# A change to a kernel

A Trainium2 kernel in Tile. Each change is traced through the code before it is run; then its result is given, and at the end why.

## The inputs

From the reference program:

~~~python
D_MODEL = 1024
BATCH = 1
SEQ = 512
DEPTH = 2
DEC_BATCH = 8
DEC_SEQ = 4
PAST_LEN = 4096
PAGE_SIZE = 128
N_MIXERS = 2
N_RWKV_LAYERS = (DEPTH + 1) // 2
N_MLSTM_LAYERS = DEPTH // 2
RW_HEAD = 64
RW_HEADS = D_MODEL // RW_HEAD
RW_DECAY_LORA = 64
RW_AAA_LORA = 64
RW_GATE_LORA = 160
RW_GN_EPS = 64e-5
ML_HEADS = 8
ML_DV = D_MODEL // ML_HEADS
ML_DK = ML_DV // 2
ML_QK = ML_HEADS * ML_DK
ML_CONV = 4
ML_CHUNK = 64
ML_IN = 2 * ML_QK + ML_HEADS * ML_DV + D_MODEL + 2 * ML_HEADS
D_FF = 2816
NORM_EPS = 1e-6
RW_NAMES = ('rw_mu', 'rw_wr', 'rw_wk', 'rw_wv', 'rw_wo', 'rw_w0', 'rw_w1', 'rw_w2', 'rw_a0', 'rw_a1', 'rw_a2',
            'rw_g1', 'rw_g2', 'rw_k_k', 'rw_k_a', 'rw_r_k', 'rw_gn_w', 'rw_gn_b')
ML_NAMES = ('ml_w_in', 'ml_b_if', 'ml_conv_w', 'ml_conv_b', 'ml_norm_w', 'ml_w_out')
kernel_name = 'rwkv7_mlstm_macaron_step'
~~~

The reference program's inputs, by name, type and shape:

~~~text
x_prompt: float32 [1, 512, 1024]
x_sample: float32 [8, 4, 1024]
state_rwkv_S: float32 [1, 8, 16, 64, 64]
state_rwkv_shift: float32 [1, 8, 1024]
state_mlstm_C: float32 [1, 8, 8, 128, 64]
state_mlstm_n: float32 [1, 8, 8, 64]
state_mlstm_m: float32 [1, 8, 8]
state_mlstm_conv: float32 [1, 8, 3, 1024]
norm_ffa: float32 [2, 1024]
ffa_wg: float32 [2, 1024, 2816]
ffa_wu: float32 [2, 1024, 2816]
ffa_wd: float32 [2, 2816, 1024]
norm_mix: float32 [2, 1024]
norm_ffb: float32 [2, 1024]
ffb_wg: float32 [2, 1024, 2816]
ffb_wu: float32 [2, 1024, 2816]
ffb_wd: float32 [2, 2816, 1024]
rw_mu: float32 [1, 6, 1024]
rw_wr: float32 [1, 1024, 1024]
rw_wk: float32 [1, 1024, 1024]
rw_wv: float32 [1, 1024, 1024]
rw_wo: float32 [1, 1024, 1024]
rw_w0: float32 [1, 1024]
rw_w1: float32 [1, 1024, 64]
rw_w2: float32 [1, 64, 1024]
rw_a0: float32 [1, 1024]
rw_a1: float32 [1, 1024, 64]
rw_a2: float32 [1, 64, 1024]
rw_g1: float32 [1, 1024, 160]
rw_g2: float32 [1, 160, 1024]
rw_k_k: float32 [1, 1024]
rw_k_a: float32 [1, 1024]
rw_r_k: float32 [1, 16, 64]
rw_gn_w: float32 [1, 1024]
rw_gn_b: float32 [1, 1024]
ml_w_in: float32 [1, 1024, 3088]
ml_b_if: float32 [1, 16]
ml_conv_w: float32 [1, 4, 1024]
ml_conv_b: float32 [1, 1024]
ml_norm_w: float32 [1, 1024]
ml_w_out: float32 [1, 1024, 1024]
norm_final: float32 [1024]
~~~

## The kernel

This version passes the check below. Parts that the changes do not touch are left out, as marked.

~~~python
import math
from contextlib import ExitStack, contextmanager
import numpy as np
import concourse.bass as bass
import concourse.tile as tile
from concourse import mybir
F32 = mybir.dt.float32
F32R = mybir.dt.float32r
F16 = mybir.dt.float16
AF = mybir.ActivationFunctionType
ALU = mybir.AluOpType
PSUM = bass.MemoryType.PSUM
DRAM = bass.MemoryType.DRAM
P = 128
D = 1024
KT = 8
FT = 22
TP = 512
NB = 8
NS = 4
TS = NB * NS
TT = TP + TS
# ... lines 23 to 28 stand in the diff
NX = 4
WW = 512
NW = 4
FILL = {0: 4, 1: 4, 2: 1, 3: 4, 5: 3, 14: 3}
FILL2 = {5: 3, 6: 3, 9: 4}
PARTS = (slice(0, HA), slice(HA, TT))
NPAIR = 8
ND = NPAIR // 2
NA2 = 10
CH = 64
# ... lines 39 to 63 left out
def const_arrays():
# ... lines 65 to 84 left out
    sm = np.ones((P, HB), f)
# ... lines 86 to 89 left out
    ss, tt = (i % 32)[:, None], np.arange(32)[None]
# ... lines 91 to 121 left out
def pack(names):
    cols, at, parts = {}, 0, []
# ... lines 124 to 188 left out
    for n, (_, arr) in PACKS.items():
# ... lines 190 to 193 left out
def give_back(o):
    y = o["yT"].reshape(D, TT).T
    yp = y[:TP].reshape(1, TP, D)
    ys = y[TP:].reshape(NB, NS, D)
    sh = o["o_shift"].reshape(P, KT, 9).transpose(2, 1, 0).reshape(9, D)
    pS = o["pS"].reshape(8, 2, 64, 64).transpose(0, 1, 3, 2).reshape(1, 1, 16, 64, 64)
    sS = o["sS"].reshape(8, 2, 64, NB, 64).transpose(3, 0, 1, 4, 2).reshape(1, NB, 16, 64, 64)
    pcn = o["pCN"].reshape(8, 64, 129)
    scn = o["sCN"].reshape(8, 2, 64, 4, 129).transpose(3, 1, 0, 2, 4).reshape(NB, 8, 64, 129)
    cv = o["o_conv"].reshape(P, 8, 9, 3).transpose(2, 3, 1, 0).reshape(9, 3, D)
    m = o["o_m"].T
    r = (yp, ys, pS, sh[:1].reshape(1, 1, D), pcn[:, :, :128].transpose(0, 2, 1).reshape(1, 1, 8, 128, 64),
         pcn[:, :, 128].reshape(1, 1, 8, 64), m[:1].reshape(1, 1, 8), cv[:1].reshape(1, 1, 3, D),
         sS, sh[1:].reshape(1, NB, D), scn[..., :128].transpose(0, 1, 3, 2).reshape(1, NB, 8, 128, 64),
         scn[..., 128].reshape(1, NB, 8, 64), m[1:].reshape(1, NB, 8), cv[1:].reshape(1, NB, 3, D))
    return tuple(np.ascontiguousarray(q, dtype=np.float32) for q in r)
class Shift:
    def __init__(self, d, by):
# ... lines 212 to 217 stand in the diff
        self.n = 0
# ... lines 219 to 224 stand in the diff
    def local(self, tag, bufs, shape, dt=F32):
        self.n += 1
        return self.lp.tile(shape, dt, tag=tag, name=f"{tag}_{self.n}", bufs=bufs)
    def unit(self, tag, bufs, dt=F32):
        return self.local(tag, bufs, [P, TT], dt)
    def a2(self, dt=F32):
        return self.tile("a2", NA2, [P, 2, TT], dt)
    def t1(self, w=HB):
        return self.tile("t1", NT1, [P, HB])[:, :w]
    def bank(self, tag, bufs, dt=F32):
        self.n += 1
        return self.psum.tile([P, 512], dt, tag=tag, name=f"{tag}_{self.n}", bufs=bufs)
    def ps(self):
        return self.bank("ps", self.nps)
    def sm(self):
# ... lines 240 to 277 left out
        self.eps, self.gneps, self.one = cs[:, 0:1], cs[:, 1:2], cs[:, 2:3]
# ... lines 279 to 281 left out
    def weight(self, ap):
        w = ap.shape[-1]
        raw, self.early = self.early, None
        if raw is None:
            raw = self.tile("wr", 3, [P, 1024])
            self.nc.sync.dma_start(raw[:, :w], ap)
        parts = []
        for c in range(0, w, WW):
            n = min(WW, w - c)
            parts.append([self.tile(t, NW, [P, WW], F32R)[:, :n] for t in ("wh", "wl")])
            self.split(*parts[-1], raw[:, c:c + n])
        def part(c):
            q, b = divmod(c.start, WW)
            return [t[:, b:b + c.stop - c.start] for t in parts[q]]
        return part
    def split(self, dst_h, dst_l, src):
# ... lines 298 to 306 stand in the diff
            ps = self.ps()[:mw, :hs.stop - hs.start]
            for k in range(KT):
                c = slice(k * mw, (k + 1) * mw)
                self.mm3(ps, *wt(c), xs[k][0][:, hs], xs[k][1][:, hs], k == 0, k == KT - 1)
            evac(i, hs, ps)
    def squares(self, k, hs, acc):
        sq = acc if k == 0 else self.t1(hs.stop - hs.start)
        self.S.activation(sq, self.x[k][:, hs], AF.Square)
        if k:
            self.V.tensor_tensor(acc, acc, sq, op=ALU.add)
    def factor(self, ps, rs, keep=False):
# ... lines 318 to 323 left out
    def norm_factor(self, rs, ps, keep=False):
        ps = ps[:, :rs.shape[-1]]
        self.T.matmul(ps, self.ones, rs, start=True, stop=True)
        self.factor(ps, rs, keep)
    def norm_split(self, g, parts=PARTS):
        ts = [self.a2(F32R) for _ in range(KT)]
        rs = [self.tile("rms", 2, [P, HB])[:, :hs.stop - hs.start] for hs in parts]
# ... lines 331 to 341 left out
    def ffn(self, name, g, parts=PARTS):
        xs, rs = self.norm_split(g, parts)
        hs_ = []
        lo_, hi_ = parts[0].start, parts[-1].stop
        parts = [(hs, slice(hs.start - lo_, hs.stop - lo_), hs.stop - hs.start) for hs in parts]
        for m in range(FT):
# ... lines 348 to 350 left out
            for i, (hs, ds, w_) in enumerate(parts):
                pg, pu = self.ps(), self.ps()
# ... lines 353 to 368 left out
        for m in range(KT):
# ... lines 370 to 372 left out
            def part(b, i, w):
                hs, ds, w_ = parts[i]
# ... lines 375 to 389 left out
    def hm(self, w, tag="hm"):
        return self.local(tag, self.nhm[tag], [P, HB], F32R)[:, :w]
    def ffn_units(self, name, g, i, groups=(0, 8, 15, FT)):
        V, S, G = self.V, self.S, self.G
        hs = PARTS[i]
        w_ = hs.stop - hs.start
        xs = []
        rs = self.tile("rms", 2, [P, HB])[:, :w_]
        h = {}
        def start():
            for k in range(KT):
                early = i == 0 and k < NX
                xs.append([self.local("xs", 2 * NX, [P, HA], F32R) if early else self.rk(i, F32R) for _ in range(2)])
            self.split_scaled(g, hs, xs)
            for k in range(KT):
# ... lines 405 to 424 stand in the diff
            for k in range(k0, k1):
                c = slice((k - k0) * P, (k - k0 + 1) * P)
                self.mm3(ps[:, :w_], *wt(c), h[k][0], h[k][1], k == k0, k == k1 - 1)
# ... lines 428 to 435 stand in the diff
        def unit(i, hs):
            if not wt:
                wt.append(self.weight(ap))
            ps = self.ps()[:, :hs.stop - hs.start]
            n = ap.shape[-1] // P
            for k in range(n):
                x = xs[k]
                self.mm3(ps, *wt[0](slice(k * P, (k + 1) * P)), x[0][:, hs], x[1][:, hs], k == 0, k == n - 1)
            evac(i, hs, ps)
        return [lambda i=i, hs=hs: unit(i, hs) for i, hs in enumerate(PARTS)]
    def project_units(self, name, ys, half):
        units = []
        for m in range(KT):
            def evac(i, hs, ps, m=m):
                self.V.tensor_tensor(self.x[m][:, hs], ps, self.x[m][:, hs], op=ALU.add)
# ... lines 451 to 453 left out
    def final(self):
        rs = [self.tile("rms", 2, [P, HB])[:, :hs.stop - hs.start] for hs in PARTS]
        with self.tc.high_priority(2000):
# ... lines 457 to 459 left out
            for i, hs in enumerate(PARTS):
# ... lines 461 to 463 left out
                for k0 in range(0, KT, per):
                    ks = range(k0, min(KT, k0 + per))
                    y = self.a2().rearrange("p a b -> p (a b)")[:, :len(ks) * w].rearrange("p (k t) -> p k t", k=len(ks))
                    for k in ks:
                        t, x, g = y[:, k - k0], self.x[k][:, hs], self.vec("nfin", k)
                        if k % 3 == 0:
                            self.S.activation(t, x, AF.Copy, scale=g)
                            self.G.tensor_tensor(t, t, rs[i], op=ALU.mult)
                        else:
                            self.V.scalar_tensor_tensor(t, x, g, rs[i], op0=ALU.mult, op1=ALU.mult)
                    self.nc.sync.dma_start(self.o["yT"][k0:ks.stop].rearrange("k p t -> p k t")[:, :, hs], y)
    def rwkv(self, before=None, after=None):
        with self.scope("rw", nps=1):
            lp = self.lp
            self.rp = lambda tag, bufs, shape, dt=F32: self.in_pool(lp, tag, bufs, shape, dt)
            self.load_pack("c_rw", self.rp)
            self.load_pack("c_scan", self.rp)
            with self.tc.tile_pool(name="spill", bufs=1, space=DRAM) as dp:
# ... lines 482 to 488 stand in the diff
                    self.rwkv_setup()
                    first, second = self.rwkv_first(0)
                    self.todo = self.ffn_units(*before, 1, (0, 4, 8, 12, 16, 19, FT))
                    self.step()
                    for q, f in enumerate(first):
# ... lines 494 to 507 stand in the diff
                    self.todo += second
                    self.rwkv_slots(10, 16)
# ... lines 510 to 516 stand in the diff
                    self.todo += self.rwkv_out(1)
                    self.step(len(self.todo))
    def step(self, n=1):
        for f in self.todo[:n]:
            f()
        del self.todo[:n]
    def in_pool(self, pool, tag, bufs, shape, dt=F32):
        self.n += 1
        return pool.tile(shape, dt, tag=tag, name=f"{tag}_{self.n}", bufs=bufs)
    @staticmethod
    def by_seq(t):
        return t.rearrange("p (b t) -> p b t", t=NS)
# ... lines 529 to 532 left out
        nc, V, S = self.nc, self.V, self.S
# ... lines 534 to 545 left out
        self.xl = self.local("xl", 1, [P, KT])
# ... lines 547 to 554 left out
    def rwkv_norm(self, i):
        nc, V, S = self.nc, self.V, self.S
# ... lines 557 to 559 left out
        rs = self.tile("rms", 2, [P, HB])[:, :hs.stop - hs.start]
# ... lines 561 to 580 left out
        for k, d in enumerate(self.dx):
# ... lines 582 to 585 left out
            else:
                sub(d[:, 0:1], self.xl[:, k:k + 1], xn[:, 0:1])
                ds, xs = self.by_seq(d[:, HA:]), self.by_seq(xn[:, HA:])
                sub(ds[:, :, 1:], xs[:, :, :NS - 1], xs[:, :, 1:])
                sub(ds[:, :, 0], self.sh0[:, k, :], xs[:, :, 0])
    def rwkv_mix(self, c, i):
        V, S = self.V, self.S
        r = []
        for k, d in enumerate(self.dx):
            xn = self.x[k][:, PARTS[i]]
            h, l = [self.hm(xn.shape[-1], "mx") for _ in range(2)]
            m = self.local("m", 3, [P, HB])[:, :xn.shape[-1]]
            V.scalar_tensor_tensor(m, d, self.vec("mu", c * 8 + k), xn, op0=ALU.mult, op1=ALU.add)
            S.copy(h, m)
            (self.G if k % 2 else V).tensor_tensor(l, m, h.bitcast(F32), op=ALU.subtract)
            r.append((h, l))
        return r
    def part_dense(self, w, ps, xs, mw=P, first=True, last=True):
        for k in range(KT):
            c = slice(k * mw, (k + 1) * mw)
            self.mm3(ps, *w(c), xs[k][0], xs[k][1], first and k == 0, last and k == KT - 1)
    def rwkv_project(self, n, c, i):
        hs = PARTS[i]
        xs = []
        def unit(m):
            ps = self.bank("pd", 2)[:, :hs.stop - hs.start]
            self.part_dense(self.weight(self.a["r_w" + n][m]), ps, xs)
            if n == "v":
                t = self.v[i][m]
# ... lines 615 to 621 stand in the diff
        w = hs.stop - hs.start
        xs = {}
        def mix(c):
            xs[c] = self.rwkv_mix(c, i)
        def unit(n, c, mw, rows, dst):
            ps = self.bank("pd", 2)[:mw, :w]
            self.part_dense(self.weight(self.a[n][0]), ps, xs[c], mw)
            t = self.t1(HB)[rows, :w]
            if c == 1:
                e = self.t1(HB)[rows, :w]
                self.act(e, ps[rows], AF.Exp, scale=-2.0)
                self.G.tensor_scalar(e, e, 1e18, None, op0=ALU.min)
                self.act(t, e, AF.Ln, bias=self.one[:t.shape[0]])
                self.act(t, t, AF.Exp, scale=-1.0)
                self.V.tensor_scalar(e, e, -1.0, 1.0, op0=ALU.mult, op1=ALU.add)
                self.V.tensor_tensor(t, t, e, op=ALU.mult)
            elif c == 4:
                S.copy(t, ps[rows])
            else:
                self.sigmoid(t, ps[rows])
            if dst is None:
                hi = self.hm(w, "mx")
                S.copy(hi[:96], t)
                S.copy(self.hg3[:32, hs], t[:32])
                self.V.tensor_tensor(self.hg3[32:64, hs], t[32:64], hi[32:64].bitcast(F32), op=ALU.subtract)
                S.copy(self.hg3[64:96, hs], t[64:96])
            else:
                self.split(dst[rows, 0, hs], dst[rows, 1, hs], t)
# ... lines 650 to 661 stand in the diff
        if self.last is not None:
            self.after(self.pre, self.last)
    def sigmoid(self, out, in_):
        self.act(out, in_, AF.Exp, scale=-1.0)
        self.G.tensor_scalar(out, out, 1e18, None, op0=ALU.min)
        self.act(out, out, AF.Ln, bias=self.one[:out.shape[0]])
        self.act(out, out, AF.Exp, scale=-1.0)
# ... lines 669 to 673 left out
    def act(self, out, in_, func, **kw):
        r = self.S.activation(out, in_, func, **kw)
        if func in (AF.Exp, AF.Ln):
            self.after(r, self.pre)
# ... lines 678 to 711 stand in the diff
        ys = [self.y[i][k] for k in range(KT)]
        def unit(m):
            self.nc.sync.dma_start(self.x[m][:, hs], self.saved[m][:, hs])
            ps = self.bank("pd", 2)[:, :w]
            self.part_dense(self.weight(self.a["r_wo"][m]), ps, ys)
            self.V.tensor_tensor(self.x[m][:, hs], ps, self.x[m][:, hs], op=ALU.add)
        return [lambda m=m: unit(m) for m in range(KT)]
    def low_rank(self, tag, ap):
        w = ap.shape[-1]
        raw = self.raw[:, :w]
        hi, lo = [self.rp(tag + t, 1, [P, w], F32R) for t in "hl"]
# ... lines 723 to 730 stand in the diff
        r, k, v, hwa = self.r[i][j], self.k[i][j], self.v[i][j], self.hwa
        ch, sq_ = self.by_chunk, lambda t: self.by_seq(t[:, HA:w])
        der = self.der
        swa = self.rp("swa", 1, [P, 2, HB])[:, :, :w]
# ... lines 735 to 740 stand in the diff
        V.tensor_scalar(swa, swa, 1e18, None, op0=ALU.min)
        self.act(swa, swa, AF.Ln, bias=self.one)
        self.act(swa, swa, AF.Exp, scale=-1.0)
        sw, a = swa[:, 0], swa[:, 1]
        V.tensor_tensor_scan(sw, self.scanm[:, :w], sw, 0.0, op0=ALU.mult, op1=ALU.add)
        p = xa[:, :w]
        self.act(p, sw, AF.Exp, scale=-DECAY)
        ip = sw
# ... lines 749 to 754 stand in the diff
        self.act(q, q, AF.Ln)
        self.act(q, q, AF.Exp, scale=-0.5)
# ... lines 757 to 759 left out
        S.activation(f, a, AF.Identity, scale=self.vec("ka", j), bias=der[:, j:j + 1])
        G.tensor_tensor(k, k, f, op=ALU.mult)
        G.tensor_tensor(a, kn, a, op=ALU.mult)
        xc, arc = [xa[:, o:o + 512].rearrange("p (c x t) -> p c x t", x=2, t=CH) for o in (0, 512)]
        V.scalar_tensor_tensor(arc[:, :, 0, 1:], ch(kn)[:, :, 1:], -1.0, ch(p)[:, :, :CH - 1], op0=ALU.mult, op1=ALU.mult)
        V.tensor_scalar(arc[:, :, 0, 0], ch(kn)[:, :, 0], -1.0, None, op0=ALU.mult)
        V.tensor_tensor(arc[:, :, 1, :], ch(r), ch(p), op=ALU.mult)
        pc = self.rp("pend", 6, [P, 12])
        S.copy(pc[:, :4], ch(p)[:, :, CH - 1])
        xs = ars = None
        if i:
            xs, ars = [self.rp(n, 6, [P, 2 * TS]).rearrange("p (x t) -> p x t", t=TS) for n in ("xs_", "ars")]
            ars0 = self.by_seq(ars[:, 0, :])
            V.scalar_tensor_tensor(ars0[:, :, 1:], sq_(kn)[:, :, 1:], -1.0, sq_(p)[:, :, :NS - 1], op0=ALU.mult, op1=ALU.mult)
            V.tensor_scalar(ars0[:, :, 0], sq_(kn)[:, :, 0], -1.0, None, op0=ALU.mult)
            V.tensor_tensor(ars[:, 1, :], r[:, HA:], p[:, HA:], op=ALU.mult)
            S.copy(pc[:, 4:], sq_(p)[:, :, NS - 1])
        for h in range(2):
            for slot, src in ((1 - h, a), (h, k)):
# ... lines 779 to 787 stand in the diff
        h16 = lambda tag, w=W: self.rp(tag, 1, [P, w], F16)
        q8 = lambda t: t[:, :W].rearrange("p (q t) -> p q t", q=8)
        q4 = lambda t: t[:, :W].rearrange("p (a c t) -> p a c t", a=2, c=4)
        wide = lambda m: m.unsqueeze(1).to_broadcast([P, 8, m.shape[-1]])
        em = lambda l: self.em16[:, l * CH:(l + 1) * CH]
        id16 = em(6)
        def each(f):
            for q in range(8):
                for g in range(2):
# ... lines 797 to 806 stand in the diff
                    T.matmul(pg[:, (1 - h) * 512 + i * P:(1 - h) * 512 + (i + 1) * P], flat(xc[R[h], i]), flat(arc[R[h], i]),
# ... lines 808 to 818 stand in the diff
        for g in range(2):
            G.tensor_tensor(q4(nl)[R[g]], gm[R[g], :, :, g, 0:CH], q4(nh)[R[g]], op=ALU.subtract)
        def part(l):
            e = self.rp("e", 2, [P, W], F16)
# ... lines 823 to 828 stand in the diff
        ti, tt = both[:, :W], both[:, W:]
        V.tensor_tensor(q8(ti), q8(pt), wide(id16), op=ALU.add)
# ... lines 831 to 840 stand in the diff
                each(lambda r, a, b: T.matmul(pd[r, b], p1s[r, a], tt[r, a], start=True, stop=True))
# ... lines 842 to 870 stand in the diff
            for h in range(2):
                T.matmul(pv[R[h], cs], v[R[h], cs], self.ident[R[h], R[h]], start=True, stop=True)
# ... lines 873 to 885 stand in the diff
        col = lambda a: slice(a * 64, (a + 1) * 64)
        reg = lambda z: self.chain[:, z * P:(z + 1) * P]
        pairs = [(a, h) for a in range(2) for h in range(2)]
        if st is not None:
            sp = self.rp("sp", 1, [P, P])
# ... lines 891 to 896 stand in the diff
            for h in range(2 if st is not None else 0):
# ... lines 898 to 918 stand in the diff
            for h in range(2):
# ... lines 920 to 925 stand in the diff
        self.st[m] = sn
    def rwkv_sample(self, j, d):
        nc, V, S, G, T = self.nc, self.V, self.S, self.G, self.T
# ... lines 929 to 934 stand in the diff
        s0 = self.local("s0", 1, [P, 512])
# ... lines 936 to 970 stand in the diff
            T.matmul(pr[Q[1 - h], :64], a0[R[h], 0:32], self.ident[R[h], R[h]], start=False, stop=True)
        rhs = t6()
# ... lines 973 to 978 stand in the diff
                cur = t6()
                V.tensor_tensor(cur[H], rhs[H], pu[H, :64], op=ALU.add)
# ... lines 981 to 993 stand in the diff
            T.matmul(pn[R[h], :], xt[H, h * 64:(h + 1) * 64], um, start=True, stop=True)
# ... lines 995 to 1001 stand in the diff
        y, bonus, hg = self.k[i][j], self.r[i][j], self.hg
        g2, gl = self.lg
# ... lines 1004 to 1013 stand in the diff
        self.act(rs, rs, AF.Exp, scale=-0.5)
        V.tensor_tensor(y, y, rs, op=ALU.mult)
        S.activation(y, y, AF.Identity, scale=self.vec("gnw", j), bias=self.vec("gnb", j))
        V.tensor_tensor(y, y, bonus, op=ALU.add)
        raw = self.raw
        self.nc.sync.dma_start(raw, self.a["r_g2"][j])
# ... lines 1020 to 1025 stand in the diff
        V.tensor_tensor(y, y, ps, op=ALU.mult)
        self.y[i][j] = self.rk(i, F32R), self.rk(i, F32R)
        self.split(*self.y[i][j], y)
    def mlstm(self):
        with self.scope("ml", nps=0):
            lp = self.lp
            self.rp = lambda tag, bufs, shape, dt=F32: self.in_pool(lp, tag, bufs, shape, dt)
            self.load_pack("c_ml", self.rp)
            self.lsel = self.rp("lsel", 1, [32, P + 4])
# ... lines 1035 to 1041 left out
            with self.scope("ml2", nps=2):
# ... lines 1043 to 1046 left out
                todo = [u for j in range(1, 4) for u in self.mlstm_qk(j, xs, rs)]
# ... lines 1048 to 1057 left out
                done, per = 0, sum(cost[:44]) / len(small)
# ... lines 1059 to 1066 left out
    def mlstm_inputs(self, xs, rs):
        nc, V, S, G, T = self.nc, self.V, self.S, self.G, self.T
# ... lines 1069 to 1091 left out
        for g in range(2):
            pss = [self.ps() for _ in range(5)]
            for kp in range(4):
                wt = self.weight(self.a["m_v"][g][kp])
# ... lines 1096 to 1104 left out
            if g == 0:
# ... lines 1106 to 1108 left out
                pt = self.ps()
# ... lines 1110 to 1126 left out
        S.activation(lf[E8], lf[E8], AF.Exp, scale=-1.0)
        S.activation(lf[E8], lf[E8], AF.Ln, bias=self.one[E8])
        fm = u("fm")
        V.tensor_scalar(fm[E8], f[E8], 0.0, None, op0=ALU.min)
        V.tensor_tensor(lf[E8], fm[E8], lf[E8], op=ALU.subtract)
        b = f
        V.tensor_tensor_scan(b[E8], msc[E8], lf[E8], 0.0, op0=ALU.mult, op1=ALU.add)
        e = u("e")
        V.tensor_tensor(e[E8], gi[E8], b[E8], op=ALU.subtract)
# ... lines 1136 to 1140 left out
        V.tensor_tensor_scan(m[E8], lf[E8], gi[E8], 0.0, op0=ALU.add, op1=ALU.max)
# ... lines 1142 to 1146 left out
        V.tensor_tensor(c, b[E8], m[E8], op=ALU.subtract)
# ... lines 1148 to 1164 left out
        S.activation(em[E8], m[E8], AF.Exp, scale=-1.0)
        pt = self.ps()
# ... lines 1167 to 1182 left out
        V, S, seq, cvo = self.V, self.S, self.by_seq, self.cvo
# ... lines 1184 to 1229 left out
    def mlstm_weights(self, j):
        V, S, T = self.V, self.S, self.T
        R = (slice(0, 64), slice(64, 128))
# ... lines 1233 to 1235 left out
        wl = self.local("wl_", 2, [P, 4])
# ... lines 1237 to 1253 left out
        px, pe = self.sm(), self.sm()
# ... lines 1255 to 1273 left out
    def mlstm_states(self, j):
        V, T = self.V, self.T
        R = (slice(0, 64), slice(64, 128))
        wS, qi, wl, kt = self.wS[j]
        pn = [self.sm() for _ in range(2)]
# ... lines 1279 to 1284 left out
        for z in range(4):
            p = pn[z // 3][:, z % 3 * 129:z % 3 * 129 + 129]
            st = self.local("st", 5, [P, 129])
# ... lines 1288 to 1294 left out
    def mlstm_values(self, j):
        nc, V, S, T = self.nc, self.V, self.S, self.T
        R = (slice(0, 64), slice(64, 128))
        wS, qi, wl, kt, st = self.wS[j]
# ... lines 1299 to 1314 left out
        pa, pb = [self.sm() for _ in range(2)], [self.sm() for _ in range(2)]
        at = lambda h, z, n=P: (pa[h] if z < 3 else pb[h])[:n, z % 3 * 129:z % 3 * 129 + 129]
# ... lines 1317 to 1337 left out
    def mlstm_sample(self, j):
        nc, V, G, T = self.nc, self.V, self.G, self.T
# ... lines 1340 to 1348 left out
        for h in range(2):
            hd = 2 * j + h
            pn = [self.sm() for _ in range(2)]
# ... lines 1352 to 1362 left out
    def mlstm_heads(self, j):
        V, S, T, cols = self.V, self.S, self.T, self.cols
        hx, sc, _ = self.hx[j]
# ... lines 1366 to 1370 left out
        V.tensor_tensor(s(3), s(2), s(2), op=ALU.mult)
        V.tensor_tensor(s(3), s(3), s(0), op=ALU.mult)
        S.activation(s(4), s(3), AF.Sqrt, scale=1.0 / 128, bias=self.eps)
        V.reciprocal(s(4), s(4))
        V.tensor_tensor(s(4), s(4), s(2), op=ALU.mult)
# ... lines 1376 to 1388 left out
def program(tc, nc, a, o, stages=STAGES):
    with ExitStack() as stack, tc.tile_pool(name="sb", bufs=1) as pool:
# ... lines 1391 to 1393 left out
        def dense(*fs):
            with t.scope("ffn"):
                for f in fs:
                    f()
# ... lines 1398 to 1415 left out
~~~

## The check

Each version is built for the chip and then run in the instruction-level simulator with its race detector on. The run must end, and the outputs must be finite and agree with the reference within bounds. A version can fail by a data race, a semaphore race, a deadlock, NaN or inf, wrong values, a read of memory that it has not written, or a refusal by the build. The simulator fills memory that was never written with NaN and refuses most reads of bytes that still belong to an earlier tile. Tile gives a tile its slot at its first write; tiles of one tag take their slots in the order in which the code first writes them, while other ready work may be reordered; a deadlock over slots is found when the kernel is built.

## Change 1, to the kernel above

~~~diff
--- before.py
+++ after.py
@@ -23,6 +23,7 @@
 HA = TP // 2
 HB = TT - HA
 OFF = 20000
+SPS = 4
 NMX = 19
 NT1 = 3
 NOG = 5
@@ -212,6 +213,21 @@
         self.d, self.by = d, by
     def __getitem__(self, k):
         return self.d[k + self.by]
+class Unit:
+    def __init__(self, *parts):
+        self.parts = parts
+    def __call__(self):
+        for _, f in self.parts:
+            f()
+class Plain:
+    def __init__(self, t, engine):
+        self.t, self.engine = t, engine
+    def matmul(self, *a, **k):
+        with self.t.tc.high_priority(-self.t.off):
+            return self.engine.matmul(*a, **k)
+    def transpose(self, *a, **k):
+        with self.t.tc.high_priority(-self.t.off):
+            return self.engine.transpose(*a, **k)
 class Trunk:
     def __init__(self, tc, nc, a, o, pool):
         self.tc, self.nc, self.a, self.o, self.pool = tc, nc, a, o, pool
@@ -219,6 +235,8 @@
         self.last = None
         self.hn = {}
         self.V, self.S, self.G, self.T = nc.vector, nc.scalar, nc.gpsimd, nc.tensor
+        self.off, self.PT = 0, Plain(self, nc.tensor)
+        self.gens = {}
     def tile(self, tag, bufs, shape, dt=F32):
         self.n += 1
         return self.pool.tile(shape, dt, tag=tag, name=f"{tag}_{self.n}", bufs=bufs)
@@ -298,9 +316,10 @@
         self.S.copy(dst_h, src)
         self.V.tensor_tensor(dst_l, src, dst_h, op=ALU.subtract)
     def mm3(self, out, wh, wl, xh, xl, start, stop):
-        self.T.matmul(out, wh, xh, start=start, stop=False)
-        self.T.matmul(out, wh, xl, start=False, stop=False)
-        self.T.matmul(out, wl, xh, start=False, stop=stop)
+        T = self.PT if self.off else self.T
+        T.matmul(out, wh, xh, start=start, stop=False)
+        T.matmul(out, wh, xl, start=False, stop=False)
+        T.matmul(out, wl, xh, start=False, stop=stop)
     def dense(self, ap, xs, evac, mw=P):
         wt = self.weight(ap)
         for i, hs in enumerate(PARTS):
@@ -405,20 +424,21 @@
                 self.squares(k, hs, rs)
             self.norm_factor(rs, self.bank("pd", 2), True)
         def up(m):
-            pg, pu = self.bank("pd", 2), self.bank("pd", 2)
-            for ps, n in ((pg, "_g"), (pu, "_u")):
-                wt = self.weight(self.a[name + n][m])
-                for k in range(KT):
-                    c = slice(k * P, (k + 1) * P)
-                    self.mm3(ps[:, :w_], *wt(c), xs[k][0], xs[k][1], k == 0, k == KT - 1)
-            s, w, e = self.t1(w_), self.t1(w_), self.t1(w_)
-            V.tensor_tensor(s, pg[:, :w_], rs, op=ALU.mult)
-            V.tensor_tensor(w, pu[:, :w_], rs, op=ALU.mult)
-            self.sigmoid(e, s)
-            G.tensor_tensor(s, s, w, op=ALU.mult)
-            G.tensor_tensor(s, s, e, op=ALU.mult)
-            h[m] = [self.hm(w_) for _ in range(2)]
-            self.split(*h[m], s)
+            ps = []
+            def half(n):
+                ps.append(self.bank("pd", 2)[:, :w_])
+                self.part_dense(self.weight(self.a[name + n][m]), ps[-1], xs)
+            def second():
+                half("_u")
+                s, w, e = self.t1(w_), self.t1(w_), self.t1(w_)
+                V.tensor_tensor(s, ps[0], rs, op=ALU.mult)
+                V.tensor_tensor(w, ps[1], rs, op=ALU.mult)
+                self.sigmoid(e, s)
+                G.tensor_tensor(s, s, w, op=ALU.mult)
+                G.tensor_tensor(s, s, e, op=ALU.mult)
+                h[m] = [self.hm(w_) for _ in range(2)]
+                self.split(*h[m], s)
+            return Unit((24, lambda: half("_g")), (24, second))
         def down(m, k0, k1):
             wt = self.weight(self.a[name + "_d"][m][:, k0 * P:k1 * P])
             ps = self.bank("pd", 2)
@@ -428,8 +448,8 @@
             V.scalar_tensor_tensor(self.x[m][:, hs], ps[:, :w_], 0.5, self.x[m][:, hs], op0=ALU.mult, op1=ALU.add)
         us = [start]
         for k0, k1 in zip(groups, groups[1:]):
-            us += [lambda m=m: up(m) for m in range(k0, k1)]
-            us += [lambda m=m, k0=k0, k1=k1: down(m, k0, k1) for m in range(KT)]
+            us += [up(m) for m in range(k0, k1)]
+            us += [Unit((3 * (k1 - k0), lambda m=m, k0=k0, k1=k1: down(m, k0, k1))) for m in range(KT)]
         return us
     def dense_units(self, ap, xs, evac):
         wt = []
@@ -482,7 +502,7 @@
                 self.saved = [dp.tile([P, TT], F32, tag=f"xs{k}", name=f"xs{k}", bufs=1) for k in range(KT)]
                 self.r, self.k, self.y = [[{}, {}] for _ in range(3)]
                 self.v = [[t[:, hs] for t in self.x] for hs in PARTS]
-                self.d, self.quad, self.st = {}, {}, {}
+                self.d, self.quad, self.st, self.xt, self.uv = [{} for _ in range(5)]
                 self.chain, self.chain_y = [self.bank("pc", 2) for _ in range(2)]
                 self.nhm = {"mx": NMX, "hm": 8}
                 with self.scope("rw1", nps=0):
@@ -494,14 +514,16 @@
                         f()
                         self.step(FILL.get(q, 0))
                     with self.tc.high_priority(OFF):
-                        self.rwkv_ahead(0)
-                        self.rwkv_square(0)
+                        self.all_of(self.rwkv_ahead(0))
+                        self.begin("quad", self.rwkv_square(0))
+                        self.all_of(self.rwkv_rows(0))
+                        self.drain("quad")
                     for q, f in enumerate(second):
                         f()
                         self.step(FILL2.get(q, 0))
                     with self.tc.high_priority(OFF):
-                        self.rwkv_value(0)
-                        self.rwkv_ahead(1)
+                        self.all_of(self.rwkv_value(0))
+                        self.all_of(self.rwkv_ahead(1))
                     first, second = self.rwkv_first(1)
                     self.todo += first
                     self.rwkv_slots(0, 10)
@@ -510,7 +532,7 @@
                 self.nhm = {"hm": 16}
                 with self.scope("rw2", nps=0):
                     with self.tc.high_priority(OFF):
-                        self.rwkv_value(ND)
+                        self.all_of(self.rwkv_value(ND))
                     self.rwkv_slots(16, 17)
                     self.todo += self.rwkv_out(0) + self.ffn_units(*after, 0)
                     self.rwkv_slots(17, 32)
@@ -615,7 +637,7 @@
             else:
                 t = getattr(self, n)[i][m] = self.rk(i)
             self.S.copy(t, ps)
-        return [lambda: xs.extend(self.rwkv_mix(c, i))] + [lambda m=m: unit(m) for m in range(KT)]
+        return [Unit((0, lambda: xs.extend(self.rwkv_mix(c, i))))] + [lambda m=m: unit(m) for m in range(KT)]
     def rwkv_low_rank(self, i):
         S = self.S
         hs = PARTS[i]
@@ -650,12 +672,12 @@
         us = []
         for c, ns in ((1, (("r_w1", P, slice(0, 64), self.hwa),)), (4, (("r_a1", P, slice(64, P), self.hwa),)),
                       (5, (("r_g1a", P, slice(0, P), self.hg), ("r_g1b", P, slice(0, 96), None)))):
-            us.append(lambda c=c: mix(c))
+            us.append(Unit((0, lambda c=c: mix(c))))
             us += [lambda n=n, c=c: unit(n[0], c, *n[1:]) for n in ns]
         return us
     def rwkv_first(self, i):
         low, k = self.rwkv_low_rank(i), self.rwkv_project("k", 2, i)
-        return ([lambda: self.rwkv_norm(i)] + low[:4] + self.rwkv_project("r", 0, i) + k[:5],
+        return ([Unit((0, lambda: self.rwkv_norm(i)))] + low[:4] + self.rwkv_project("r", 0, i) + k[:5],
                 k[5:] + low[4:] + self.rwkv_project("v", 3, i))
     def keep_table(self):
         self.pre = self.S.preload_act_table_set("natural_log_exp_and_others")
@@ -678,34 +700,96 @@
         return r
     def rwkv_ahead(self, m):
         if m < 2 * ND:
-            self.d[m] = [self.rwkv_prep(2 * (m % ND) + a, m // ND) for a in range(2)]
+            self.d[m] = []
+            for a in range(2):
+                yield from self.rwkv_prep(2 * (m % ND) + a, m // ND, self.d[m])
     def rwkv_square(self, m):
         if m < 2 * ND:
-            self.quad[m] = self.rwkv_quad(self.d[m])
+            yield from self.rwkv_quad(m, self.d[m])
     def rwkv_value(self, m):
         if m < 2 * ND:
             uv = self.rp("uv", 2, [P, 1024]).rearrange("p (a c h v) -> p a c h v", a=2, c=4, h=2)
             for a in range(2):
-                self.rwkv_tokens(2 * (m % ND) + a, m // ND, self.d[m][a]["v"], uv[:, a])
-            self.quad[m] += (uv,)
+                yield from self.rwkv_tokens(2 * (m % ND) + a, m // ND, self.d[m][a]["v"], uv[:, a])
+            self.uv[m] = uv
+    def rwkv_samples(self, m):
+        i, j = divmod(m, ND)
+        for a in range(2):
+            yield from self.rwkv_sample(2 * j + a, self.d[m][a])
+    def rwkv_finishes(self, m):
+        i, j = divmod(m, ND)
+        for a in range(2):
+            yield from self.rwkv_finish(2 * j + a, i, m)
+    def begin(self, name, gen):
+        self.gens[name] = [gen, next(gen, None)]
+    def advance(self, name):
+        g = self.gens[name]
+        g[1] = next(g[0], None)
+        if g[1] is None:
+            del self.gens[name]
+    def drain(self, *names):
+        for name in names:
+            while name in self.gens:
+                self.advance(name)
+    def rwkv_phase(self, places):
+        with self.tc.high_priority(OFF):
+            self.off = OFF
+            seen = set()
+            for name in list(self.gens):
+                place = self.gens[name][1]
+                if place in places and (place == "s" or place not in seen):
+                    seen.add(place)
+                    self.advance(name)
+            self.off = 0
     def rwkv_slots(self, t0, t1):
+        todo = [p for u in self.todo for p in (u.parts if isinstance(u, Unit) else ((24, u),))]
+        self.todo = []
+        total, left, n = sum(c for c, _ in todo), 0, 2 * SPS * (t1 - t0)
+        done, k = 0, 0
+        def dense():
+            nonlocal done, k
+            k += 1
+            while todo and done + todo[0][0] / 2 <= total * k / n:
+                c, f = todo.pop(0)
+                done += c
+                f()
         for t in range(t0, t1):
             m, c = divmod(t, 4)
             i, j = divmod(m, ND)
             with self.tc.high_priority(OFF):
+                self.off = OFF
                 if c == 0:
-                    self.rwkv_square(m + 1)
-                    if m + 1 != ND:
-                        self.rwkv_value(m + 1)
+                    self.drain("quad", "px", "value", "ahead", "sample")
+                    if m + 1 < 2 * ND:
+                        self.begin("px", self.rwkv_rows(m + 1))
+                        self.begin("quad", self.rwkv_square(m + 1))
+                        if m + 1 != ND:
+                            self.begin("value", self.rwkv_value(m + 1))
+                    if i:
+                        self.begin("sample", self.rwkv_samples(m))
                 if c == 2:
-                    self.rwkv_ahead(m + 2)
-                if i and c in (0, 1):
-                    self.rwkv_sample(2 * j + c, self.d[m][c])
-                self.rwkv_chunk(m, c)
+                    self.begin("ahead", self.rwkv_ahead(m + 2))
+                self.begin("chunk", self.rwkv_chunk(m, c))
+                self.off = 0
+            for q in range(SPS):
+                self.rwkv_phase(("s",))
+                dense()
+                self.rwkv_phase(("pq", "ps"))
+                dense()
+            with self.tc.high_priority(OFF):
+                self.off = OFF
+                self.drain("chunk")
                 if c == 3:
-                    for a in range(2):
-                        self.rwkv_finish(2 * j + a, i, m)
-            self.step(-(-len(self.todo) // (t1 - t)))
+                    self.drain("finish", "sample")
+                    self.begin("finish", self.rwkv_finishes(m))
+                if t == 4 * ND or t == 8 * ND - 1:
+                    self.drain("finish")
+                self.off = 0
+        while todo:
+            todo.pop(0)[1]()
+    def all_of(self, gen):
+        for _ in gen:
+            pass
     def rwkv_out(self, i):
         hs = PARTS[i]
         w = hs.stop - hs.start
@@ -723,8 +807,8 @@
         self.nc.sync.dma_start(raw, ap)
         self.split(hi, lo, raw)
         return hi, lo
-    def rwkv_prep(self, j, i):
-        nc, V, S, G, T = self.nc, self.V, self.S, self.G, self.T
+    def rwkv_prep(self, j, i, out_):
+        nc, V, S, G, T = self.nc, self.V, self.S, self.G, self.PT
         R = (slice(0, 64), slice(64, 128))
         hs = PARTS[i]
         w = hs.stop - hs.start
@@ -735,6 +819,7 @@
         wa2 = self.low_rank("la", self.a["r_wa2"][j])
         xa = self.a2().rearrange("p a b -> p (a b)")
         for e, rows in enumerate(R):
+            yield "s"
             ps = self.bank("pq", 1)[:, :w]
             self.mm3(ps, wa2[0][rows], wa2[1][rows], hwa[rows, 0, hs], hwa[rows, 1, hs], True, True)
             self.act(swa[:, e], ps, AF.Exp, scale=-1.0, bias=der[:, 8 + e * 8 + j:9 + e * 8 + j])
@@ -749,6 +834,7 @@
         self.act(ip, sw, AF.Exp, scale=DECAY)
         q = self.one_wide[0][:, :w]
         S.activation(q, k, AF.Square, scale=self.vec("kk", j))
+        yield "pq"
         ps = self.bank("pq", 1)[:, :w]
         T.matmul(ps, self.bones, q, start=True, stop=True)
         V.tensor_scalar(q, ps, 1e-24, None, op0=ALU.max)
@@ -779,9 +865,9 @@
                 V.tensor_tensor(xc[R[h], :, slot, :], ch(src)[R[h]], ch(ip)[R[h]], op=ALU.mult)
                 if i:
                     V.tensor_tensor(xs[R[h], slot, :], src[R[h], HA:], ip[R[h], HA:], op=ALU.mult)
-        return {"xc": xc, "xs": xs, "arc": arc, "ars": ars, "pc": pc, "y": k, "v": v}
-    def rwkv_quad(self, ds):
-        V, S, G, T = self.V, self.S, self.G, self.T
+        out_.append({"xc": xc, "xs": xs, "arc": arc, "ars": ars, "pc": pc, "y": k, "v": v})
+    def rwkv_quad(self, m, ds):
+        V, S, G, T = self.V, self.S, self.G, self.PT
         R = (slice(0, 64), slice(64, 128))
         W = 8 * CH
         pb = lambda: self.wide_bank()
@@ -797,10 +883,10 @@
                     f(R[g], slice(q * CH, (q + 1) * CH), slice(W + q * CH, W + (q + 1) * CH))
         flat = lambda t: t.rearrange("p x t -> p (x t)")
         gm = self.rp("gm", 2, [P, 2048]).rearrange("p (a c h t) -> p a c h t", a=2, c=4, h=2)
-        xt = self.rp("xt", 2, [P, 1024])
         mask = self.maskg.unsqueeze(1).to_broadcast([P, 4, P])
         for a, d in enumerate(ds):
             xc, arc = d["xc"], d["arc"]
+            yield "s"
             pg = pb()
             for i in range(4):
                 for h in range(2):
@@ -808,11 +894,6 @@
                              start=True, stop=True)
             for h in range(2):
                 V.tensor_tensor(gm[:, a, :, h, :], pg[:, h * 512:(h + 1) * 512].rearrange("p (c t) -> p c t", c=4), mask, op=ALU.mult)
-        for a, d in enumerate(ds):
-            px = self.bank("pq", 1)
-            for i in range(4):
-                T.transpose(px[:, i * P:(i + 1) * P], flat(d["xc"][:, i]), self.ident)
-            S.copy(xt[:, a * 512:(a + 1) * 512], px)
         nh, nl = h16("nh"), h16("nl")
         for g in range(2):
             S.copy(q4(nh)[R[g]], gm[R[g], :, :, g, 0:CH])
@@ -823,6 +904,7 @@
             G.tensor_tensor(q8(e), q8(nh), wide(em(l)), op=ALU.mult)
             return e
         e = part(0)
+        yield "s"
         pt = pb()
         each(lambda r, a, b: T.matmul(pt[r, a], e[r, a], id16[r], start=True, stop=True))
         both = h16("ti", 2 * W)
@@ -831,10 +913,12 @@
         V.tensor_tensor(q8(tt), q8(e), wide(id16), op=ALU.add)
         for l in range(1, 6):
             e = part(l)
+            yield "s"
             p1 = pb()
             each(lambda r, a, b: T.matmul(p1[r, a], e[r, a], ti[r, a], start=True, stop=True))
             p1s = h16("p1s")
             S.copy(p1s, p1[:, :W])
+            yield "s"
             pd = pb()
             each(lambda r, a, b: T.matmul(pd[r, a], tt[r, a], p1s[r, a], start=True, stop=True))
             if l < 5:
@@ -842,29 +926,39 @@
             for x in range(2 if l < 5 else 1):
                 z = slice(x * W, (x + 1) * W)
                 V.tensor_tensor(both[:, z], both[:, z], pd[:, z], op=ALU.add)
-        pt = pb()
-        each(lambda r, a, b: T.matmul(pt[r, a], ti[r, a], id16[r], start=True, stop=True))
-        S.copy(tt, pt[:, :W])
+        yield "s"
         pr = pb()
+        each(lambda r, a, b: T.matmul(pr[r, b], ti[r, a], id16[r], start=True, stop=True))
         def residual(r, a, b):
             T.matmul(pr[r, a], id16[r], id16[r], start=True, stop=False)
             T.matmul(pr[r, a], nl[r, a], ti[r, a], start=False, stop=False)
             T.matmul(pr[r, a], nh[r, a], ti[r, a], start=False, stop=True)
         each(residual)
+        S.copy(tt, pr[:, W:])
         r_ = self.rp("e", 2, [P, W], F16)
         V.tensor_tensor(r_, pr[:, :W], ti, op=ALU.subtract)
+        yield "s"
         pf = pb()
         each(lambda r, a, b: T.matmul(pf[r, a], r_[r, a], tt[r, a], start=True, stop=True))
         tf = self.rp("tf", 2, [P, W])
         V.tensor_tensor(tf, tt, pf[:, :W], op=ALU.add)
-        return gm, tf, xt
+        self.quad[m] = gm, tf, self.xt[m]
+    def rwkv_rows(self, m):
+        self.xt[m] = xt = self.rp("xt", 2, [P, 1024])
+        for a, d in enumerate(self.d[m]):
+            yield "pq"
+            px = self.bank("pq", 1)
+            for i in range(4):
+                self.PT.transpose(px[:, i * P:(i + 1) * P], d["xc"][:, i].rearrange("p x t -> p (x t)"), self.ident)
+            self.S.copy(xt[:, a * 512:(a + 1) * 512], px)
     def wide_bank(self):
         self.n += 1
         return self.psum.tile([P, 1024], F32, tag="b", name=f"b_{self.n}", bufs=1)
     def rwkv_tokens(self, j, i, v, uv):
-        V, S, T = self.V, self.S, self.T
+        V, S, T = self.V, self.S, self.PT
         R = (slice(0, 64), slice(64, 128))
         r, k = self.r[i][j], self.k[i][j]
+        yield "s"
         pv = self.bank("pq", 1)
         for c in range(4):
             cs = slice(c * CH, (c + 1) * CH)
@@ -873,13 +967,15 @@
         for h in range(2):
             S.copy(uv[R[h], :, h, :], pv[R[h], :4 * CH].rearrange("p (c t) -> p c t", c=4))
         V.scalar_tensor_tensor(r, r, self.vec("rk", j), k, op0=ALU.mult, op1=ALU.mult)
+        yield "pq"
         ps = self.bank("pq", 1)[:, :r.shape[-1]]
         T.matmul(ps, self.bones, r, start=True, stop=True)
         V.tensor_tensor(r, ps, v, op=ALU.mult)
     def rwkv_chunk(self, m, c):
-        V, S, T = self.V, self.S, self.T
+        V, S, T = self.V, self.S, self.PT
         R = (slice(0, 64), slice(64, 128))
-        gm, tf, xt, uv = self.quad[m]
+        gm, tf, xt = self.quad[m]
+        uv = self.uv[m]
         ds = self.d[m]
         st = self.st.get((m - ND) if c == 0 else m)
         arc, pc = [d["arc"] for d in ds], [d["pc"][:, c:c + 1] for d in ds]
@@ -891,6 +987,7 @@
             for a in range(2):
                 S.activation(sp[:, col(a)], st[:, col(a)], AF.Copy, scale=pc[a])
         pr, pu, pn = reg(c % 2), reg(2), reg(3)
+        yield "s"
         for a in range(2):
             for h in range(2):
                 T.matmul(pr[R[1 - h], col(a)], gm[R[h], a, c, 1 - h, 0:64], uv[R[h], a, c, h, :], start=True, stop=st is None)
@@ -898,21 +995,17 @@
                 T.matmul(pr[R[1 - h], col(a)], arc[a][R[h], c, 0, :], st[R[h], col(a)], start=False, stop=True)
         rhs = self.rp("sm", 3, [P, P])
         V.tensor_copy(rhs, pr)
+        yield "s"
         for a in range(2):
             for g in (1, 0):
                 T.matmul(pu[R[g], col(a)], tf[R[g], (a * 4 + c) * CH:(a * 4 + c + 1) * CH], rhs[R[g], col(a)], start=True, stop=True)
         two = lambda t: t.rearrange("p (a v) -> p a v", a=2)
         V.tensor_copy(uv[R[1], :, c, 0, :], two(pu[R[1]]))
         S.copy(uv[R[0], :, c, 1, :], two(pu[R[0]]))
+        yield "s"
         for a, h in pairs:
             z = (a * 4 + c) * P + h * 64
             T.matmul(pn[R[h], col(a)], xt[:, z:z + 64], uv[:, a, c, h, :], start=True, stop=True)
-        sn = self.rp("stp", ND, [P, P]) if m < ND and c == 3 else self.rp("sm", 3, [P, P])
-        for a in range(2):
-            if st is None:
-                V.tensor_scalar(sn[:, col(a)], pn[:, col(a)], pc[a], None, op0=ALU.mult)
-            else:
-                V.scalar_tensor_tensor(sn[:, col(a)], pn[:, col(a)], pc[a], sp[:, col(a)], op0=ALU.mult, op1=ALU.add)
         out = lambda a: slice(a * 4 * CH + c * CH, a * 4 * CH + (c + 1) * CH)
         py = self.chain_y
         for a in range(2):
@@ -920,6 +1013,12 @@
                 T.matmul(py[R[h], out(a)], uv[:, a, c, h, :], gm[:, a, c, 1 - h, 64:128], start=True, stop=st is None)
             for h in range(2 if st is not None else 0):
                 T.matmul(py[R[h], out(a)], st[R[h], col(a)], arc[a][R[h], c, 1, :], start=False, stop=True)
+        sn = self.rp("stp", ND, [P, P]) if m < ND and c == 3 else self.rp("sm", 3, [P, P])
+        for a in range(2):
+            if st is None:
+                V.tensor_scalar(sn[:, col(a)], pn[:, col(a)], pc[a], None, op0=ALU.mult)
+            else:
+                V.scalar_tensor_tensor(sn[:, col(a)], pn[:, col(a)], pc[a], sp[:, col(a)], op0=ALU.mult, op1=ALU.add)
         if c == 3:
             for a in range(2):
                 S.copy(ds[a]["y"][:, :HA], py[:, a * HA:(a + 1) * HA])
@@ -929,6 +1028,7 @@
         R = (slice(0, 64), slice(64, 128))
         Q = (slice(0, 32), slice(32, 64))
         H = slice(0, 64)
+        T = self.PT
         xs, ars, y, v, pl = d["xs"], d["ars"], d["y"], d["v"], d["pc"][:, 4:]
         t5 = lambda: self.local("sa", 5, [P, P])
         t6 = lambda: self.local("sb", 3, [P, 64])
@@ -936,35 +1036,38 @@
         nc.sync.dma_start(s0, self.a["S0"][j])
         s0v = s0.rearrange("p (b v) -> p b v", b=NB)
         gm = t5().rearrange("p (h t) -> p h t", h=2)
-        for h in range(2):
-            pg = self.ps()
-            T.matmul(pg[H, :64], xs[R[h]].rearrange("p x t -> p (x t)"),
+        yield "s"
+        pg = self.ps()
+        pa = pg[:, 128:192]
+        for h in range(2):
+            T.matmul(pg[H, h * 64:(h + 1) * 64], xs[R[h]].rearrange("p x t -> p (x t)"),
                      ars[R[h]].rearrange("p x t -> p (x t)"), start=True, stop=True)
-            V.tensor_tensor(gm[H, 1 - h, :], pg[H, :64], self.masks[H], op=ALU.mult)
+        for b in range(NB):
+            for h in range(2):
+                T.matmul(pa[R[h], b * 8:(b + 1) * 8], s0v[R[h], b, :],
+                         ars[R[h], :, b * NS:(b + 1) * NS], start=True, stop=True)
+        for h in range(2):
+            V.tensor_tensor(gm[H, 1 - h, :], pg[H, h * 64:(h + 1) * 64], self.masks[H], op=ALU.mult)
+        a0 = t5()
+        S.copy(a0[:, :64].rearrange("p (x b t) -> p x b t", x=2, t=NS),
+               pa.rearrange("p (b x t) -> p x b t", x=2, t=NS))
         nt = t5()
         V.tensor_tensor(nt[H, :64].rearrange("p (h t) -> p h t", h=2), gm[H, :, 0:32],
                         self.bds[H].rearrange("p (h t) -> p h t", h=2), op=ALU.mult)
         V.tensor_tensor(xs.rearrange("p x (b t) -> p x b t", t=NS), xs.rearrange("p x (b t) -> p x b t", t=NS),
                         pl.unsqueeze(1).unsqueeze(3).to_broadcast([P, 2, NB, NS]), op=ALU.mult)
+        vd = nt[:, 64:128]
+        G.tensor_copy(vd.rearrange("p (x t) -> p x t", x=2), v[:, HA:].unsqueeze(1).to_broadcast([P, 2, TS]))
+        yield "s"
         px = self.ps()
         T.transpose(px[H, :P], xs.rearrange("p x t -> p (x t)"), self.ident)
+        T.transpose(px[H, P:2 * P], vd, self.ident)
         xt = t5()
         S.copy(xt[H], px[H, :P])
-        vd = nt[:, 64:128]
-        G.tensor_copy(vd.rearrange("p (x t) -> p x t", x=2), v[:, HA:].unsqueeze(1).to_broadcast([P, 2, TS]))
-        pv = self.ps()
-        T.transpose(pv[H, :P], vd, self.ident)
         uv = t5().rearrange("p (h v) -> p h v", h=2)
         for h in range(2):
-            S.copy(uv[Q[h], h, :], pv[Q[h], h * 64:(h + 1) * 64])
-        pa = self.ps()
-        for b in range(NB):
-            for h in range(2):
-                T.matmul(pa[R[h], b * 8:(b + 1) * 8], s0v[R[h], b, :],
-                         ars[R[h], :, b * NS:(b + 1) * NS], start=True, stop=True)
-        a0 = t5()
-        S.copy(a0[:, :64].rearrange("p (x b t) -> p x b t", x=2, t=NS),
-               pa[:, :64].rearrange("p (b x t) -> p x b t", x=2, t=NS))
+            S.copy(uv[Q[h], h, :], px[Q[h], P + h * 64:P + (h + 1) * 64])
+        yield "s"
         pr = self.ps()
         for h in range(2):
             T.matmul(pr[Q[1 - h], :64], gm[Q[h], 1 - h, 0:32], uv[Q[h], h, :], start=True, stop=False)
@@ -973,6 +1076,7 @@
         S.copy(rhs[H], pr[H, :64])
         cur = rhs
         for it in range(3):
+            yield "s"
             pu = self.ps()
             T.matmul(pu[H, :64], nt[H, :64], cur[H], start=True, stop=True)
             if it < 2:
@@ -981,13 +1085,15 @@
             else:
                 V.tensor_tensor(uv[Q[1], 0, :], rhs[Q[1]], pu[Q[1], :64], op=ALU.add)
                 V.tensor_tensor(uv[Q[0], 1, :], rhs[Q[0]], pu[Q[0], :64], op=ALU.add)
-        py = self.ps()
+        yield "s"
+        py = self.bank("pq", 1)
         for h in range(2):
             T.matmul(py[R[h], :32], uv[H, h, :], gm[H, 1 - h, 32:64], start=True, stop=True)
         V.tensor_tensor(y[:, HA:], py[:, :32], a0[:, 32:64], op=ALU.add)
         G.tensor_tensor(s0v, s0v, pl.unsqueeze(2).to_broadcast([P, NB, 64]), op=ALU.mult)
         pn = self.ps()
         for h in range(2):
+            yield "s"
             um = self.local("um", 1, [64, 512])
             G.tensor_tensor(um.rearrange("p (b v) -> p b v", b=NB), uv[H, h, :].unsqueeze(1).to_broadcast([64, NB, 64]),
                             self.seqm[H].unsqueeze(2).to_broadcast([64, NB, 64]), op=ALU.mult)
@@ -995,7 +1101,7 @@
         V.tensor_tensor(s0, s0, pn, op=ALU.add)
         nc.sync.dma_start(self.o["sS"][j], s0)
     def rwkv_finish(self, j, i, m):
-        V, S, T = self.V, self.S, self.T
+        V, S, T = self.V, self.S, self.PT
         hs = PARTS[i]
         pb = self.ps
         w = hs.stop - hs.start
@@ -1004,10 +1110,12 @@
         if i:
             self.nc.sync.dma_start(self.o["pS"][j], self.st[m][:, j % 2 * 64:(j % 2 + 1) * 64])
         rs = sq = self.one_wide[1][:, :w]
+        yield "ps"
         ps = pb()[:, :w]
         T.matmul(ps, self.cen, y, start=True, stop=True)
         S.copy(y, ps)
         S.activation(sq, ps, AF.Square)
+        yield "ps"
         pv = pb()[:, :w]
         T.matmul(pv, self.bones, sq, start=True, stop=True)
         self.act(rs, pv, AF.Ln, scale=1.0 / 64, bias=self.gneps)
@@ -1020,6 +1128,7 @@
         S.copy(g2, raw)
         V.tensor_tensor(gl, raw[:, :P], g2[:, :P].bitcast(F32), op=ALU.subtract)
         V.tensor_tensor(g2[64:96, P:], raw[64:96, P:], g2[64:96, P:].bitcast(F32), op=ALU.subtract)
+        yield "ps"
         ps = pb()[:, :w]
         self.mm3(ps, g2[:, :P], gl, hg[:, 0, hs], hg[:, 1, hs], True, False)
         T.matmul(ps, g2[:96, P:], self.hg3[:, hs], start=False, stop=True)
~~~

### Trace

1. The hunks, in order.
- `SPS = 4`, `Unit`, `Plain`: new constant; `Plain` wraps `matmul` and `transpose` in a priority shift. `mm3` picks `PT` when `self.off` is set.
- `up(m)`: split into two parts, each taking one `pd` bank (bufs 2).
- `self.xt`, `self.uv`: new dicts; `quad` becomes a 3-tuple.
- `rwkv_ahead`, `square`, `value`, `prep`, `quad`, `tokens`, `chunk`, `sample`, `finish`: become generators; `rwkv_slots` interleaves them, 4 phases per slot.
- `rwkv_quad`: the `ti` transpose moves into `pr[:, W:]`; the `xt` transposes move to `rwkv_rows`.
- `rwkv_chunk`: the `sn` block moves below the `py` matmuls.
- `rwkv_sample`: `pg` and `pa` share one `ps` tile, `px` and `pv` share one, `py` moves to `pq`, and `pn = self.ps()` precedes two yields.
- `rwkv_finish`: three `yield "ps"`.

2. Phase rule. An "s" phase advances every generator standing at "s". A ("pq","ps") phase advances the first at each place. `begin` runs a body up to its first yield.

3. `up`: `dense()` runs parts in list order, so `ps[0]` and `ps[1]` hold both `pd` slots until `second` reads them. No rwkv generator takes `pd`. The next `pd` tile comes after those reads.

4. Are generators finished before their results are used?
- `quad` has 2+1+10+1+1 = 15 yields against 16 "s" phases in four slots.
- `px` has 2 "pq" yields and ends in the first two q of slot c=0, so `self.xt[m]` exists when `self.quad[m]` is set.
- `ahead(m+2)` begins at c=2 with s,s,pq twice: it ends at q=0 of c=3.
- `chunk` has 3 yields against 4 phases.
- `ahead(4)` begins at t=10, after `rwkv_slots(0, 10)` ends with `while todo`, so part-1 projections in `first` are traced.
- `ahead(5)` begins at t=14, where `k[1][3]` is in `first` (`k[:5]`) but `k[1][2..3]` only are needed. For t=10..15 that closes.
- `finish(3)` begins at t=15 and is drained at t=16 by `t == 4 * ND`, before `rwkv_out(0)` units read `self.y[0]`.

5. `finish(m)` now runs during the slots of m+1. It has 6 "ps" yields, one per q, so it ends at q=1 of slot c=1. It reads `self.st[m]` and writes no chain bank. For i=1, `self.st[m]` is an `sm` tile (bufs 3), DMA'd at begin for a=0 and at q=2 of slot c=0 for a=1. Chunk c=0 allocates `rhs` at q=0 and `sn` at q=2, making three tiles of the tag with `self.st[m]`. The fourth, `rhs` of c=1, comes after that DMA is traced. `drain("finish", "sample")` precedes `begin("finish")`, so `y[:, HA:]` is written first.

6. Tag `ps` has one slot (`self.scope("rw", nps=1)`; how nested scopes with `nps=0` treat it is in left-out lines). Users at slot c=0 of m=5 (t=20) are `sample(5)` and `finish(4)`. Each finish segment takes `pb()`, and its reads of that tile are traced before the next yield.
Sample segments: q0 `pg`, q1 `px`, q2 `pr`, q3 `pu` it 0. Slot c=1: q0 it 1, q1 it 2, q2 `py` and `pn = self.ps()`, q3 h=0. Slot c=2: q0 h=1 plus the final add.
`pn` is live across a yield from c=1 q3 to c=2 q0. Finish's last `ps` segment was c=1 q1, so no `ps` tile is written in between. For a=1 the generator has 9 yields. It runs c=2 q1 to c=3 q3 (7 phases) and the drain takes the rest, before finish(m) begins. The slot closes.

7. Tag `pq` (bufs 1): every segment of prep, rows, tokens and sample `py` writes its tile and reads it before the next yield. In prep, `e=1` `act(swa[:, e], ps…)` precedes `yield "pq"`. No cycle arises.

8. Shared SBUF scratch across yields.
- `self.raw`: `low_rank` DMAs and splits it without a yield between. Finish DMAs `raw` and consumes it before its third yield.
- `g2`, `gl` cross one yield, with finish the only writer.
- `one_wide[0]` belongs to prep and `one_wide[1]` to finish. `rs` is consumed inside the a it belongs to.
- `e` (bufs 2): quad only.
- `uv` (bufs 2): uv(m+1) is first written at c=0 of m, after chunk(m-1, 3) is drained. `xt`, `gm` and `tf` follow the same pattern.

9. `sa` (5 slots): `gm`, `a0`, `nt`, `xt`, `uv` are still five tiles. For a=1, `gm` is first written in the segment after a=0 ends. `s0` (bufs 1) is loaded after the a=0 store is traced.

10. Does the merged `pg` bank collide? The tile is one [128, 512] bank.
`T.matmul(pg[H, h * 64:(h + 1) * 64], xs[R[h]]…, ars[R[h]]…)`:
- h=0: operands on partitions 0–63, row tile 0, output partitions 0–63, columns 0–63.
- h=1: operands on partitions 64–127, row tile 64, output again partitions 0–63 (`H`), columns 64–127.
The two matmuls are consecutive on TensorE, in the same bank and the same quadrants 0 and 1, from different row tiles. The old code took `pg = self.ps()` inside the h loop. With one slot, the second matmul waited for the VectorE read of the first tile, and that wait is removed with the block.
The Trainium skill, "PSUM — Partial Sum Buffer", states that different row tiles cannot access one bank at the same time and that software must synchronise them. It measured the collision error for two row-tile writes into one bank and quadrant at four or more columns; here each write has 64.
Tile orders two TensorE instructions by queue only, which does not cover row tiles. The outputs are disjoint columns and no other engine's read lies between them, since the `gm` reads follow all 18 matmuls. Nothing printed separates the pair.

11. The same tile continues with `pa[R[h], b*8:(b+1)*8]`. At b=0, h=0, row tile 0 writes partitions 0–63, directly behind the row-tile-64 write to partitions 0–63, which is a second unordered pair. The `pa` pairs among themselves use quadrants 0–1 against 2–3 and do not meet.

12. Remaining moves.
- Quad: `pr[r, b]` lies in the second bank of the wide tile and `residual` in the first. Row g writes only `R[g]` partitions. `tt` is copied before `pf` reads it.
- `px`: both transposes use all 128 rows, so one row tile, and nothing accumulates.
- `start=True` clears bits, not data, so `pg` columns 0–127 survive the `pa` writes.
- Chunk: `py` reads `st`, bound before `sn` is written.

13. Weighing. No slot cycle or unwritten read shows in the printed lines. Steps 10 and 11 give a PSUM bank conflict between row tiles, present in the code on every schedule and first met at `sample(4)`, slot t=16, q=0. Left-out scope lines leave room for a build-time slot or space fault, which the printed lines do not show. The forecast is a data race on the `pg` bank.

Verdict before the run: it fails with a data race (chance of passing: 22 in 100).

### Result

The version failed with a data race.

~~~text
PsumBankConflict: PSUM bank conflict (core 0): PE WRITE(ps_2194_11885) and the earlier PE WRITE(ps_2194_11885) both use PSUM bank 7, partitions 0-31, and nothing orders them: the earlier instruction is PE instruction #7646 and engine PE is only synchronized with PE instructions through #7572. PSUM collision: two Tensor Engine matmuls from different row tiles (stationary operands at SBUF partitions 0 and 64, tiling mode 64x64) write the same PSUM bank quadrant (partitions 0-63 and 0-63) without ordering. The PE array runs different row tiles of one tiling mode concurrently; on trn2 this is NRT error 1004 (PSUM_COLLISION) at 4 or more fp32 columns per matmul and silently wrong sums at 1-2 columns.
Prior Instruction I-11886 :  PE Matmult out=[dt.float32@ps_2194_11885_set:[[512, 64], [1, 64]]] in=[dt.float32@ars_1949_10264_set:[[64, 64], [1, 64]], dt.float32@xs__1948_10263_set:[[64, 64], [1, 64]]] start_tensor_calc=True stop_tensor_calc=True tile_size=(64, 64) tile_position=(0, 0) 
Current Instruction I-11887 :  PE Matmult out=[dt.float32@ps_2194_11885_set+64:[[512, 64], [1, 64]]] in=[dt.float32@ars_1949_10264_set+4096:[[64, 64], [1, 64]], dt.float32@xs__1948_10263_set+4096:[[64, 64], [1, 64]]] start_tensor_calc=True stop_tensor_calc=True tile_size=(64, 64) tile_position=(64, 0)  update:S[PE_49]+=6
~~~

## Trying a fix

Steps 10 and 11 found it: #7646 (I-11886) and I-11887 are the `h=0` and `h=1` `pg` matmuls, in one `ps` bank. Moving only the row-tile-64 `pg` output to a `pq` bank also removes step 11's pair, keeping `pa` merged.

~~~diff
--- before.py
+++ after.py
@@ -1038,8 +1038,8 @@
         gm = t5().rearrange("p (h t) -> p h t", h=2)
         yield "s"
-        pg = self.ps()
-        pa = pg[:, 128:192]
-        for h in range(2):
-            T.matmul(pg[H, h * 64:(h + 1) * 64], xs[R[h]].rearrange("p x t -> p (x t)"),
+        pg = self.ps(), self.bank("pq", 1)
+        pa = pg[0][:, 128:192]
+        for h in range(2):
+            T.matmul(pg[h][H, h * 64:(h + 1) * 64], xs[R[h]].rearrange("p x t -> p (x t)"),
                      ars[R[h]].rearrange("p x t -> p (x t)"), start=True, stop=True)
         for b in range(NB):
@@ -1048,5 +1048,5 @@
                          ars[R[h], :, b * NS:(b + 1) * NS], start=True, stop=True)
         for h in range(2):
-            V.tensor_tensor(gm[H, 1 - h, :], pg[H, h * 64:(h + 1) * 64], self.masks[H], op=ALU.mult)
+            V.tensor_tensor(gm[H, 1 - h, :], pg[h][H, h * 64:(h + 1) * 64], self.masks[H], op=ALU.mult)
         a0 = t5()
         S.copy(a0[:, :64].rearrange("p (x b t) -> p x b t", x=2, t=NS),
~~~

In the `ps` bank partitions 0-63 now see only row tile 0, and partitions 64-127 only row tile 64; `pq` holds the other product. No bank is added. The `pq` tile is written and read before the next yield, so its single slot should close in code order. The remaining risk is a second fault in the new interleaving, such as the `ps` tile `pn` held across yields, or in left-out lines. A pass is more likely than not. Chance of passing: 77 in 100.

The patched version passed the check.

The pass bears out the separate `pq` bank; by the code it cures the fault on every schedule, since row tile 64 no longer writes partitions 0-63 of the `ps` tile; no chip ran it. The merge into one `ps` tile is given up for one product, which must now wait for the single `pq` slot, while `pa` stays merged. The forecast's doubt about `pn` did not come true. No other printed place needs mending.

## Why change 1 failed

The rule is in the Trainium skill, "PSUM — Partial Sum Buffer": software must keep different row tiles of one tiling mode out of one bank and quadrant at once, disjoint columns included, and queue order is not enough. Before the change each `h` took its own `ps` tile, and with `nps=1` the second write likely waited for the first VectorE read. A chip would be harmed: that page measured error 1004 at such widths (not run on a chip).

The trace in hindsight. Step 10 decided it, naming the pair that the message reports. Step 11's second pair went unreported; the patched version lacks it too, as the row-64 Gram write goes to the `pq` bank.

Step 4 is false at "it ends at q=0 of c=3": `ahead(m+2)` has six yields and passes one at q=0, two at q=1, one at q=2 and two at q=3, so it ends at q=3 of c=2. The slip does not affect the forecast.

Three more details are off without effect. Step 1's "4 phases per slot" are four rounds of two phases each. Step 5's end at q=1 of slot c=1 does not hold for `finish(3)`, drained at the end of t=16, or for `finish(7)`, drained at t=31. Step 8's "uv(m+1) is first written at c=0 of m" does not hold for `uv(4)`, which `self.all_of(self.rwkv_value(ND))` writes after t=15.

Step 6's single `ps` slot, and step 10's old wait, rested on left-out scope lines. The build accepted the kernel, settling step 13's slot and space doubt.

To carry over. When several matmul outputs are merged into one PSUM tile, list each matmul's operand start partition and output quadrants. Two writes from different row tiles of one tiling mode into the same bank and quadrant can collide even on disjoint columns, unless a wait or an explicit drain separates them.
